# A change to a kernel

A Trainium2 kernel in Tile. Each change is traced through the code before it is run; then its result is given, and at the end why.

## The inputs

From the reference program:

~~~python
D_MODEL = 1024
BATCH = 1
SEQ = 512
DEPTH = 1
MEM_LEN = 256
MLA_HEADS = 8
QK_NOPE = 64
QK_ROPE = 32
V_HEAD = 64
Q_LORA = 256
KV_LORA = 256
ROPE_THETA = 10000.0
Q_BLOCK = 128
S5_GROUP_CH = 16
S5_WIDTH = 512
S5_GROUPS = S5_WIDTH // S5_GROUP_CH
S5_STATE = 64
DT_MIN = 1e-3
DT_MAX = 1e-1
XATTN_HEADS = 4
XATTN_HEAD_DIM = 128
N_EXPERTS = 64
TOP_K = 8
N_EXPERT_GROUPS = 8
TOPK_GROUPS = 4
EXPERT_FF = 256
SHARED_FF = 256
ROUTED_SCALE = 2.5
MOE_BLOCK = 128
LN_EPS = 1e-5
RMS_EPS = 1e-6
DEEPNORM_ALPHA = (2.0 * DEPTH) ** 0.25
DEEPNORM_BETA = (8.0 * DEPTH) ** -0.25
IN_SIZES = (Q_LORA, KV_LORA, QK_ROPE, S5_WIDTH, D_MODEL, D_MODEL)
IN_WIDTH = sum(IN_SIZES)
IN_OFFSETS = tuple(int(v) for v in np.cumsum(IN_SIZES)[:-1])
kernel_name = "hybrid_mla_s5_gated_deepnorm_moe"
_first_inputs = setup_inputs
_narrow_inputs = setup_inputs
~~~

The reference program's inputs, by name, type and shape:

~~~text
x: float32 [1, 512, 1024]
mem: float32 [1, 256, 1024]
positions: int32 [1, 512]
w_in: float32 [1, 1024, 3104]
q_norm_g: float32 [1, 256]
kv_norm_g: float32 [1, 256]
w_uq: float32 [1, 256, 768]
w_ukv: float32 [1, 256, 1024]
w_mla_o: float32 [1, 512, 1024]
s5_a_re: float32 [1, 32, 64]
s5_a_im: float32 [1, 32, 64]
s5_log_dt: float32 [1, 32]
s5_b_re: float32 [1, 32, 64, 16]
s5_b_im: float32 [1, 32, 64, 16]
s5_c_re: float32 [1, 32, 16, 64]
s5_c_im: float32 [1, 32, 16, 64]
s5_d: float32 [1, 512]
w_s5_glu: float32 [1, 512, 2048]
w_out: float32 [1, 1024, 1024]
ln1_g: float32 [1, 1024]
ln1_b: float32 [1, 1024]
mem_ln_g: float32 [1, 1024]
mem_ln_b: float32 [1, 1024]
w_xq: float32 [1, 1024, 512]
w_xkv: float32 [1, 1024, 1024]
w_xo: float32 [1, 512, 1024]
ln2_g: float32 [1, 1024]
ln2_b: float32 [1, 1024]
w_router: float32 [1, 1024, 64]
router_bias: float32 [1, 64]
w_exp_gu: float32 [1, 64, 1024, 512]
w_exp_down: float32 [1, 64, 256, 1024]
w_sh_gu: float32 [1, 1024, 512]
w_sh_down: float32 [1, 256, 1024]
ln3_g: float32 [1, 1024]
ln3_b: float32 [1, 1024]
~~~

## The kernel

This version passes the check below. Parts that the changes do not touch are left out, as marked.

~~~python
import math
from contextlib import ExitStack
import numpy as np
import concourse.bass as bass
from concourse import mybir
from concourse._compat import with_exitstack
from concourse.masks import make_identity
F32 = mybir.dt.float32
F32R = mybir.dt.float32r
F16 = mybir.dt.float16
BF16 = mybir.dt.bfloat16
I32 = mybir.dt.int32
AF = mybir.ActivationFunctionType
OP = mybir.AluOpType
AX = mybir.AxisListType
PSUM = bass.MemoryType.PSUM
DRAM = bass.MemoryType.DRAM
P = 128
T = 512
NT = T // P
D = 1024
KD = D // P
MEM = 256
NMT = MEM // P
HEADS = 8
NOPE = 64
ROPE = 32
VH = 64
QL = 256
KVL = 256
S5W = 512
GI = 16
STEP = 4
CHUNKS = T // STEP
NI = 8
NJ = CHUNKS // NI
XH = 4
NE = 64
NG = 8
TOPK = 8
FF = 256
ALPHA = 2.0 ** 0.25
LN_EPS = 1e-5
RMS_EPS = 1e-6
ROUTED = 2.5
BIG = 1.0e30
OOB = 8192
LAG = 3
WQ = (1, 3)
PRB = 4
GLS = (2, 6, 10, 14, 20, 24, 28, 31)
CAP = 96
O_Q = 0
O_KV = 256
O_KR = 512
O_U = 544
O_GA = 1056
O_GB = 2080
TWO_PI = 2.0 * math.pi
PI_A = 6.28125
PI_B = math.floor((TWO_PI - PI_A) * 2.0 ** 21) / 2.0 ** 21
PI_C = TWO_PI - PI_A - PI_B
MAGIC = 12582912.0
LN2_A = 0.693359375
LN2_B = math.log(2.0) - LN2_A
PI_MAX = 3.1415925
DBG = None
AHEAD = 1500
AH = 4
AD = 4
NX = 4
GX = 3
DROT = ["en", "wraw", "gx", "wraw"]
UPS = (2, 1, 1, 1, 5, 1)
DNS = (0, 2)
AG = 4
NA = 3
MAN = {mybir.EngineType.PE, mybir.EngineType.Activation, mybir.EngineType.DVE}
GB = 55
LASTN = 2
CUT3 = 736
PXB = 4
TPOS = {"end": ((0,0),(0,1),(1,0),(1,1))}
LNP = ("GG","GG","VG","VV")
YAN = {62: 6, 63: 2}
TCK = dict(schedule_with_timeline_sim=True)
@with_exitstack
def layer(ctx, tc, x, mem, positions, w_in, q_norm_g, kv_norm_g, w_uq, w_ukv, w_mla_o,
# ... lines 89 to 92 left out
    V, S, G, PE = nc.vector, nc.scalar, nc.gpsimd, nc.tensor
    def dump(name, ap):
        if DBG is not None and name in DBG:
            nc.sync.dma_start(DBG[name], ap.bitcast(F32) if ap.dtype == F32R else ap)
    const = ctx.enter_context(tc.tile_pool(name="const", bufs=1))
    ring = ctx.enter_context(tc.tile_pool(name="ring", bufs=1))
    keep = ctx.enter_context(tc.tile_pool(name="keep", bufs=1))
    psum = ctx.enter_context(tc.tile_pool(name="psum", bufs=1, space=PSUM))
    dram = ctx.enter_context(tc.tile_pool(name="scratch", bufs=1, space=DRAM))
    def acc(name):
        return psum.tile([P, 512], F32, tag="acc", bufs=3, name=name)
    def fill(name):
        return psum.tile([P, 512], F32, tag="fill", bufs=1, name=name)
    def four(name):
        return [(acc if i < 3 else fill)(f"{name}{i}") for i in range(4)]
    def aux(name):
        return psum.tile([P, 512], F32, tag="aux", bufs=2, name=name)
    def trp(name):
        return psum.tile([P, 512], F32, tag="tr", bufs=2, name=name)
    def load(src, name, shape, place=None, eng=None):
        pool, tag, bufs = place or (ring, "wraw", 2)
        t = pool.tile([P, 2048], F32, tag=tag, bufs=bufs, name=name)
        a, b = shape
        v = t[:, :a * b].rearrange("p (a b) -> p a b", a=a)
        (eng or nc.sync).dma_start(v, src)
        return v
    def hilo(name, shape, place=None):
        a, b = shape
        pool, bufs = place or (ring, 2)
        h = pool.tile([P, 2048], F32R, tag="whi", bufs=bufs, name=name + "h")
        l = pool.tile([P, 2048], F32R, tag="wlo", bufs=bufs, name=name + "l")
        return tuple(z[:, :a * b].rearrange("p (a b) -> p a b", a=a) for z in (h, l))
    def split(h, l, src, eng=None):
        a = S.copy(h, src)
        b = (eng or V).tensor_tensor(l, src, h.bitcast(F32), OP.subtract)
        return a.ins, b.ins
    def weight(src, name, shape, place=None, eng=None, ahead=True):
        r = load(src, name + "r", shape)
        h, l = hilo(name, shape, place)
        with tc.high_priority(offset=AHEAD if ahead else 0):
            split(h, l, r, eng)
        return h, l
    def project(units, outs, lhs, rhs):
        n = sum(z[0].shape[1] for z in units)
        k0 = 0
        for u in units:
            kn = u[0].shape[1]
            for i, o in enumerate(outs):
                for k in range(kn):
                    lh, ll = lhs(i, k0 + k, u[0][:, k], u[1][:, k])
                    rh, rl = rhs(i, k0 + k, u[0][:, k], u[1][:, k])
                    mm3(o, lh, ll, rh, rl, k0 + k == 0, k0 + k == n - 1)
            k0 += kn
    def cols_of(m):
        return slice(m * P, (m + 1) * P)
    def by_weight(i, k, h, l):
        return h[:, cols_of(i)], l[:, cols_of(i)]
    def whole(i, k, h, l):
        return h, l
    def mm3(o, lh, ll, rh, rl, start, stop):
        PE.matmul(o, lh, rh, start=start, stop=False)
        PE.matmul(o, lh, rl, start=False, stop=False)
        PE.matmul(o, ll, rh, start=False, stop=stop)
    def rsqrt(name, v, eps, c=1.0):
        n = v.shape[1]
        w = const.tile([P, 4, 4], F32, tag="rsq", bufs=4, name=name)
# ... lines 159 to 172 left out
    ident = const.tile([P, P], F32, name="ident")
    make_identity(nc, ident)
    one1 = const.tile([1, P], F32, name="one1")
    G.memset(one1, 1.0)
    mix_stack = ExitStack()
    xin = mix_stack.enter_context(tc.tile_pool(name="xin", bufs=1))
# ... lines 179 to 181 left out
    for t in range(NT):
        a = xin.tile([P, D], F32, name=f"x{t}")
# ... lines 184 to 188 left out
    xh = keep.tile([P, KD, T], F32R, tag="big", bufs=2, name="xh")
    xl = keep.tile([P, KD, T], F32R, tag="big", bufs=2, name="xl")
# ... lines 191 to 198 left out
    def w_cols(c0, name, eng=None):
        return [weight(w_inv[:, 4 * q:4 * q + 4, c0:c0 + 512], f"{name}{q}", (4, 512), None, eng) for q in range(2)]
    c2_stack, cf_stack, cq_stack = ExitStack(), ExitStack(), ExitStack()
    c2p = c2_stack.enter_context(tc.tile_pool(name="c2p", bufs=1, side="right"))
    cfp = cf_stack.enter_context(tc.tile_pool(name="cfp", bufs=1, side="right"))
    mla = cq_stack.enter_context(tc.tile_pool(name="mla", bufs=1))
    identb = mla.tile([P, P], BF16, name="identb")
    V.tensor_copy(identb, ident)
    causal = mla.tile([P, P], BF16, name="causal")
# ... lines 208 to 210 left out
    def c2(name, dt=F32):
        return c2p.tile([P, T], dt, tag="c2", bufs=16, name=name)
    rows = cfp.tile([P, 512], F32, tag="m2", bufs=3, name="rows")[:20, :P]
    r0 = 0
    COL = {}
# ... lines 216 to 222 left out
    cols = const.tile([P, 20], F32, name="cols")
    V.tensor_copy(cols, tp[:, :20])
    def col(nm, k):
        return cols[:, COL[nm] + k:COL[nm] + k + 1]
    cf = cfp.tile([P, 4, T], F32, name="cf")
# ... lines 228 to 232 left out
    ssq = const.tile([P, NT, 2], F32, name="ssq")
    pls = four("pl")
    project(wq, pls, lambda i, k, h, l: (xh[:, k, cols_of(i)], xl[:, k, cols_of(i)]), whole)
    for t in range(NT):
        pl = pls[t]
        c = cfp.tile([P, 512], F32, tag="m2", bufs=3, name=f"lat{t}")
# ... lines 239 to 241 left out
        ms = const.tile([P, 2], F32, tag="ms", bufs=2, name=f"ms{t}")
# ... lines 243 to 253 left out
    s5 = s5k.enter_context(tc.tile_pool(name="s5", bufs=1))
    ujs = s5.tile([P, 2 * GI, STEP, 16], F32, tag="uy", name="ujs")
    wu = w_cols(O_U, "wu")
    def reduce_angle(ang, k, turn):
        V.tensor_scalar(k, ang, 1.0 / TWO_PI, turn, OP.mult, OP.add)
        V.tensor_scalar(k, k, MAGIC, None, OP.add)
        V.tensor_scalar(k, k, MAGIC, None, OP.subtract)
        for c in (PI_A, PI_B, PI_C):
            V.scalar_tensor_tensor(ang, k, -c, ang, OP.mult, OP.add)
    nat = s5.tile([P, 4, P], F32, tag="fac", name="nat")[:GI]
    nc.sync.dma_start(nat[:, 0, :], s5_a_re[0].rearrange("(a b) p -> a (b p)", b=2))
    nc.sync.dma_start(nat[:, 1, :], s5_a_im[0].rearrange("(a b) p -> a (b p)", b=2))
    ldt = s5.tile([GI, 2], F32, name="ldt")
# ... lines 267 to 272 left out
    sp = s5.tile([P, 16, GI], F32, name="sp")
    A_R, A_I, DT, MAG, TH, SN, CSN, KK, DEN, NR, T1, T2, CO_R, CO_I = range(14)
    def q(i):
        return sp[:, i, :]
    V.tensor_copy(sp[:, 0:3, :], tp[:, 0:3 * GI].rearrange("p (a b) -> p a b", a=3))
    def expo(v, r, k, p):
        V.tensor_scalar(r, v, -104.0, 89.0, OP.max, OP.min)
        V.tensor_scalar(k, r, 1.0 / math.log(2.0), MAGIC, OP.mult, OP.add)
        V.tensor_scalar(k, k, MAGIC, None, OP.subtract)
# ... lines 282 to 294 left out
    for dst, turn in ((SN, 0.0), (CSN, 0.25)):
        V.tensor_tensor(q(TH), q(A_I), q(DT), OP.mult)
        reduce_angle(q(TH), q(KK), turn)
        V.tensor_scalar(q(TH), q(TH), turn * TWO_PI, PI_MAX, OP.add, OP.min)
        V.tensor_scalar(q(TH), q(TH), -PI_MAX, None, OP.max)
        S.activation(q(dst), q(TH), AF.Sin)
    pw = s5.tile([P, 2, STEP + 1, GI], F32, name="pw")
# ... lines 302 to 318 left out
    tmpc = s5.tile([P, 4 * GI * 2], F32, name="tmpc")
# ... lines 320 to 336 left out
    ap = s5.tile([P, 2, NI + 1, GI], F32, name="ap")
# ... lines 338 to 342 left out
    api = s5.tile([P, 2, 2, GI], F32, name="api")
# ... lines 344 to 346 left out
    braw = s5.tile([P, 2, GI, 16], F32, tag="p2", bufs=1, name="braw")
    nc.sync.dma_start(braw[:, 0], s5_b_re[0].rearrange("(a b) p h -> (b p) a h", b=2))
    nc.sync.dma_start(braw[:, 1], s5_b_im[0].rearrange("(a b) p h -> (b p) a h", b=2))
    tmp3 = s5.tile([P, GI * 16], F32, name="tmp3")
    bb = s5.tile([P, 2, GI, 16], F32, name="bb")
# ... lines 352 to 357 left out
    cst = s5.tile([P, 2, GI, 16], F32, name="cst")
    for c, src in ((0, s5_c_re), (1, s5_c_im)):
        cn = s5.tile([P, 4, 2, 64], F32, tag="tpz", name=f"cn{c}")
# ... lines 361 to 370 left out
    dsb = s5.tile([P, 2 * GI * 16], F32, tag="p2", bufs=1, name="dsb")
    nc.sync.dma_start(dsb[:, :], s5_d[0:1, :].to_broadcast([P, 512]))
    dmask = s5.tile([P, 16], F32, name="dmask")
# ... lines 374 to 379 left out
    U = s5.tile([P, GI, NI, NJ], F32, name="U")
# ... lines 381 to 387 left out
    inv_row = cfp.tile([P, 512], F32, tag="m2", bufs=3, name="inv_row")[:1, :P]
# ... lines 389 to 393 left out
    trn_row = cfp.tile([P, 512], F32, tag="m2", bufs=3, name="trn_row")[:1, :P]
    G.memset(trn_row, 0.0)
    G.memset(trn_row[:, 64:96], 0.25)
    rc = const.tile([P, 2], F32, name="rope_cols")
# ... lines 398 to 401 left out
    cs = mla.tile([P, T], F32, name="cs")
    posi = cfp.tile([P, T], I32, tag="m2", bufs=3, name="posi")
    ang = cfp.tile([P, T], F32, tag="m2", bufs=3, name="ang")
# ... lines 405 to 410 left out
    ph = const.tile([P, 1], F32, name="phase")
    V.tensor_scalar(ph, rc[:, 1:2], TWO_PI, None, OP.mult)
    V.tensor_scalar(ang[h64], ang[h64], ph[h64], PI_MAX, OP.add, OP.min)
    V.tensor_scalar(ang[h64], ang[h64], -PI_MAX, None, OP.max)
    S.activation(cs[h64], ang[h64], AF.Sin)
    dump("cs", cs[h64])
    krr = load(w_inv[:, :, O_KR:O_KR + ROPE], "krr", (KD, ROPE))
    krw = ring.tile([P, 2048], F32R, tag="whi", bufs=2, name="krw")[:, :KD * P].rearrange("p (a b) -> p a b", a=KD)
    split(krw[:, :, 64:96], krw[:, :, 0:32], krr)
    for a, b in ((96, 80), (112, 64), (32, 16), (48, 0)):
        V.tensor_copy(krw[:, :, a:a + 16], krw[:, :, b:b + 16].bitcast(F32))
    pk = aux("pk")
    for k in range(KD):
        PE.matmul(pk, krw[:, k, :], xh[:, k, :], start=(k == 0), stop=False)
        PE.matmul(pk, krw[:, k, :], xl[:, k, :], start=False, stop=(k == KD - 1))
    kr = mla.tile([P, T], F32, name="kr")
    kr2 = cfp.tile([P, T], F32, tag="m2", bufs=3, name="kr2")
# ... lines 428 to 434 left out
    QG = GI // 4
    halves = [slice(0, 64), slice(64, 128)]
    tmp4 = tmp3
    bd = s5.tile([P, 2, QG, 2, STEP, 16], F32, name="bd")
    G.memset(bd, 0.0)
    tzs = [s5.tile([P, 2, STEP, QG, 16], F32, name=f"tz{Q}") for Q in range(4)]
    im01 = s5.tile([P, 2, 2, QG, P], F32, tag="uy", name="im01")
    ims = [im01[:, 0], im01[:, 1]] + [s5.tile([P, 2, QG, P], F32, name=f"im{Q}") for Q in (2, 3)]
    vv = s5.tile([P, 2, GI, NI + 1, NJ], F32, name="vv")
# ... lines 444 to 446 left out
    def factors(Q, p0, a, sign, name, E):
        qs = slice(Q * QG, (Q + 1) * QG)
        w = s5.tile([P, 2, QG, STEP, 16], F32, tag="fac", name=name)
# ... lines 450 to 460 left out
    for Q in range(4):
# ... lines 462 to 466 left out
        for c in range(2):
# ... lines 468 to 470 left out
            (S.copy if c else V.tensor_copy)(ims[Q][:, c], tp.rearrange("p (a b) -> p a b", a=4))
        pkc = aux(f"pkc{Q}")
        kc = pkc[:, :QG * 16].rearrange("p (g h) -> p g h", h=16)
        for g in range(QG):
# ... lines 475 to 477 left out
        ks = s5.tile([P, QG, 16], F32, tag="ks", bufs=2, name=f"ks{Q}")
# ... lines 479 to 489 left out
        for c in range(2):
            pv = aux(f"pv{Q}{c}")
            for k in range(QG):
                PE.matmul(pv[:, k * P:(k + 1) * P], ims[Q][:, c, k, :], U[:, Q * QG + k].rearrange("p i j -> p (i j)"),
                          start=True, stop=True)
            (S.copy if c else V.tensor_copy)(vv[:, c, qs, 1:NI + 1, :], pv.rearrange("p (a i j) -> p a i j", a=4, i=NI))
    tpz = s5.tile([P, 1024], F32, tag="tpz", name="tpz")
    zz = s5.tile([P, 2, GI, NJ], F32, name="zz")
# ... lines 498 to 517 left out
    ys = s5.tile([P, STEP, 2 * GI, 16], F32, tag="uy", name="ys")
# ... lines 519 to 526 left out
    for Q in (3, 0, 1, 2):
        qs = slice(Q * QG, (Q + 1) * QG)
        E = G if Q == 3 else V
# ... lines 530 to 539 left out
    for Q in range(4):
        py = aux(f"py{Q}")
        for k in range(QG):
            o = py[:, k * P:(k + 1) * P]
# ... lines 544 to 550 left out
    def gates():
        sg = []
        for i, c0 in enumerate((O_GA, O_GA + 512, O_GB, O_GB + 512)):
            wg = w_cols(c0, f"wg{i}", G if i in (0,3) else V)
            pg = four(f"pg{i}_")
            project(wg, pg, by_weight, lambda m, k, h, l: (xh[:, k, :], xl[:, k, :]))
            for m in range(4):
                g = c2(f"sg{i}{m}")
                S.activation(g, pg[m], AF.Sigmoid)
                sg.append(g)
        return sg
    sg = gates()
    yT = keep.tile([P, 2, 4, T], F32R, tag="big", bufs=2, name="yT")
# ... lines 564 to 574 left out
    att = at_stack.enter_context(tc.tile_pool(name="att", bufs=1))
    cT = att.tile([P, 2, 4, T], F32R, name="cT")
# ... lines 577 to 580 left out
    r2 = r2_stack.enter_context(tc.tile_pool(name="ring2", bufs=1, side="right"))
# ... lines 582 to 593 left out
    vt = att.tile([P, NT, HEADS * VH], F32, name="vt")
    def value(t):
        pv = acc(f"pvv{t}")
        for k in range(2):
            a, b = (z[:, 1, k].rearrange("p h c -> p (h c)") for z in (kvh, kvl))
            mm3(pv, cT[:, 0, 2 + k, t * P:(t + 1) * P], cT[:, 1, 2 + k, t * P:(t + 1) * P], a, b, k == 0, k == 1)
        S.copy(vt[:, t, :], pv)
    qT, kT = {}, {}
    def query(h):
        pq = acc(f"pq{h}")
        for k in range(2):
            mm3(pq, uh[:, k, h, :], ul[:, k, h, :], cT[:, 0, k, :], cT[:, 1, k, :], k == 0, k == 1)
        a = att.tile([P, T], F32, tag="qh", bufs=5, name=f"qh{h}")
        S.copy(a[0:64], pq[0:64])
        V.tensor_tensor(a[h64], pq[h64], cs[h64], OP.mult)
        qT[h] = a
    def key(h):
        pk = acc(f"pkn{h}")
        for k in range(2):
            a, b = (z[:, 0, k, h:h + 2, :].rearrange("p h c -> p (h c)") for z in (kvh, kvl))
            mm3(pk, a, b, cT[:, 0, 2 + k, :], cT[:, 1, 2 + k, :], k == 0, k == 1)
        for j in range(2):
            a = att.tile([P, T], F32, tag="kh", bufs=5, name=f"kh{h + j}")
            S.copy(a[0:64], pk[j * 64:j * 64 + 64])
            G.tensor_copy(a[h64], kr[h64])
            kT[h + j] = a
    def softmax(pool, name, ps, n, scale, pr):
        st = const.tile([P, 4], F32, tag="sm", bufs=6, name=name)
        V.tensor_reduce(st[:, 0:1], ps, AX.X, OP.max)
        V.tensor_scalar(st[:, 1:2], st[:, 0:1], -scale, None, OP.mult)
        marks[name[:4]] = S.activation(pr, ps, AF.Exp, bias=st[:, 1:2], scale=scale, accum_out=st[:, 2:3]).ins
        V.reciprocal(st[:, 3:4], st[:, 2:3])
        V.tensor_scalar(pr, pr, st[:, 3:4], None, OP.mult)
    aT = keep.tile([P, 2, 4, T], F32R, tag="big", bufs=2, name="aT")
    prs, pts, pos = {}, {}, {}
    def scores(h, qb):
        n = (qb + 1) * P
        ps = acc(f"ps{h}{qb}")
        PE.matmul(ps[:, :n], qT[h][:, qb * P:(qb + 1) * P], kT[h][:, :n], start=True, stop=False)
        PE.matmul(ps[:, n - P:n], identb, causal, start=False, stop=True)
        pr = att.tile([P, T], F32, tag="pr", bufs=PRB, name=f"pr{h}{qb}")
        softmax(att, f"sm{h}{qb}", ps[:, :n], n, 96.0 ** -0.5, pr[:, :n])
        prs[h, qb] = pr
    def turn_probs(h, qb):
        n = (qb + 1) * P
        if qb == 0:
            pts[h] = att.tile([P, NT, NT, P], F32, tag="pt", bufs=2, name=f"pt{h}")
        pr = prs.pop((h, qb))
        tp = trp(f"prT{h}{qb}")
        for kb in range(qb + 1):
            PE.transpose(tp[:, kb * P:(kb + 1) * P], pr[:, kb * P:(kb + 1) * P], ident)
        (S.copy if qb % 2 else V.tensor_copy)(pts[h][:, qb, 0:qb + 1, :], tp[:, :n].rearrange("p (a b) -> p a b", b=P))
    def mixed(h):
        hp, j = h // 2, h % 2
        if j == 0:
            pos[hp] = aux(f"po{hp}")
        pt = pts.pop(h)
        for kb in range(NT):
            PE.matmul(pos[hp][j * 64:j * 64 + 64, kb * P:], vt[:, kb, h * VH:(h + 1) * VH], pt[:, kb:, kb, :],
                      start=(kb == 0), stop=(kb == NT - 1))
        if j == 1:
            split(aT[:, 0, hp], aT[:, 1, hp], pos[hp])
    w_g = w_s5_glu[0].rearrange("(k p) n -> p k n", p=P)
    def glu_weight(mg, val):
        c0 = (0 if val else D) + mg * 512
        return weight(w_g[:, :, c0:c0 + 512], f"wg{val}{mg}", (4, 512), (r2, 1))
    def glu(wg, mg, m, val):
        M = 4 * mg + m
        pg = (fill if val else acc)(f"pgl{val}{M}")
        for k in range(4):
            mm3(pg, wg[0][:, k, cols_of(m)], wg[1][:, k, cols_of(m)], yT[:, 0, k], yT[:, 1, k], k == 0, k == 3)
        if val:
            V.tensor_tensor(sg[8 + M], pg, sg[8 + M], OP.mult)
        else:
            sgl = att.tile([P, T], F32, tag="sgl", bufs=2, name=f"sgl{M}")
            S.activation(sgl, pg, AF.Sigmoid)
            G.tensor_tensor(sg[8 + M], sg[8 + M], sgl, OP.mult)
    zero = mla.tile([P, P], F32, name="zero")
    G.memset(zero, 0.0)
    ysum = [dram.tile([T, D], F32, name=f"ysum{i}") for i in range(NA)]
# ... lines 674 to 676 left out
    with tc.manual_schedule(engines={mybir.EngineType.PE}):
# ... lines 678 to 693 left out
        for i in range(len(steps) + LAG + 1):
            if i < len(steps):
                scores(*steps[i])
                hp, r = i // 8 + 1, i % 8
                if hp < HEADS // 2 and r in (1, 3, 5):
                    (key if r == 5 else query)(2 * hp + (r == 3))
                if i in GLS:
                    glu(wg, n // 4, n % 4, 1)
                    n += 1
                    if n == 4:
                        wg = glu_weight(1, 1)
            if i >= LAG and i - LAG < len(steps):
                turn_probs(*steps[i - LAG])
            d = i - LAG - 1
            if d >= 0 and d % 4 == 3:
                mixed(d // 4)
    r2_stack.close()
# ... lines 711 to 713 left out
    xrp = ctx.enter_context(tc.tile_pool(name="xrp", bufs=1))
    def ybuf(name):
        return xrp.tile([P, D], F32, tag="y", bufs=4, name=name)
    post = po_stack.enter_context(tc.tile_pool(name="post", bufs=1))
    xa_stack = ExitStack()
    xap = xa_stack.enter_context(tc.tile_pool(name="xap", bufs=1))
# ... lines 720 to 724 left out
    def residual(w_list, kn, lh, ll, name, scale):
        for nh in range(2):
            w = w_list(nh)
            pr = four(f"{name}{nh}")
            project(w, pr, lambda t, k, h, l: (lh(k, t), ll(k, t)), whole)
            for t in range(NT):
                V.scalar_tensor_tensor(xr[t][:, nh * 512:(nh + 1) * 512], xr[t][:, nh * 512:(nh + 1) * 512], scale, pr[t],
                                       OP.mult, OP.add)
    def normalize(a, name, apply=True):
        st = const.tile([P, 2, 6], F32, tag="bn", bufs=4, name=name + "s")
        mv = const.tile([P, 2], F32, tag="mv", bufs=4, name=name + "m")
        for j in range(2):
            V.bn_stats(st[:, j, :], a[:, j * 512:(j + 1) * 512])
        V.bn_aggr(mv, st.rearrange("p a b -> p (a b)"))
        r = rsqrt(name, mv[:, 1:2], LN_EPS)
        if not apply:
            return mv[:, 0:1], r
        nb = const.tile([P, 1], F32, tag="nb", bufs=4, name=name + "b")
        V.scalar_tensor_tensor(nb, mv[:, 0:1], -1.0, r, OP.mult, OP.mult)
        S.activation(a, a, AF.Identity, scale=r, bias=nb)
    def transposed(a, name, g, b, h, l, pool):
        for q in range(2):
            tp = trp(f"{name}T{q}")
            tf = pool.tile([P, 4, P], F32, tag="tf", bufs=2, name=f"{name}f{q}")
            for k in range(4):
                kk = 4 * q + k
                PE.transpose(tp[:, k * P:(k + 1) * P], a[:, kk * P:(kk + 1) * P], ident)
            for k in range(4):
                kk = 4 * q + k
                S.activation(tf[:, k, :], tp[:, k * P:(k + 1) * P], AF.Identity, scale=col(g, kk), bias=col(b, kk))
            V.tensor_copy(h[:, 4 * q:4 * q + 4, :], tf)
            V.tensor_tensor(l[:, 4 * q:4 * q + 4, :], tf, h[:, 4 * q:4 * q + 4, :].bitcast(F32), OP.subtract)
    def affine(E, a, m, r, g, b, name):
        if E is V:
            V.scalar_tensor_tensor(a, a, m, g, OP.subtract, OP.mult)
            return V.scalar_tensor_tensor(a, a, r, b, OP.mult, OP.add).ins
        nb = const.tile([P, 1], F32, tag="nb", bufs=4, name=name + "b")
        V.scalar_tensor_tensor(nb, m, -1.0, r, OP.mult, OP.mult)
        S.activation(a, a, AF.Identity, scale=r, bias=nb)
        G.tensor_tensor(a, a, g, OP.mult)
        return G.tensor_tensor(a, a, b, OP.add).ins
# ... lines 766 to 781 left out
    def affine_rows(g, b, scale, name, pool):
        o = []
        for i, src in enumerate((g, b)):
            t = pool.tile([P, D], F32, tag="gb", bufs=2, name=f"{name}{i}")
            nc.sync.dma_start(t, src[0:1, :].to_broadcast([P, D]))
            if scale != 1.0:
                G.tensor_scalar(t, t, scale, None, OP.mult)
            o.append(t)
        return o
    w_o = w_mla_o[0].rearrange("(k p) n -> p k n", p=P)
    mh, ml = [], []
    for mg in range(2):
        wa = weight(w_o[:, :, mg * 512:(mg + 1) * 512], f"wo{mg}", (4, 512))
        for m in range(4):
            M = 4 * mg + m
# ... lines 797 to 801 left out
            mx = xap.tile([P, T], F32, tag="qx", bufs=4, name=f"mx{M}")
# ... lines 803 to 807 left out
    mmT = xap.tile([P, 2, KD, MEM], F32R, tag="mmT", name="mmT")
    for t in range(NMT):
        a = post.tile([P, D], F32, tag="gb", bufs=2, name=f"mem{t}")
# ... lines 811 to 818 left out
    ering = ctx.enter_context(tc.tile_pool(name="ering", bufs=1, side="right"))
    x1h = keep.tile([P, KD, T], F32R, tag="big", bufs=2, name="x1h")
    x1l = keep.tile([P, KD, T], F32R, tag="big", bufs=2, name="x1l")
# ... lines 822 to 827 left out
    def gx_half(name):
        return plc.tile([P, 4, 512], F32, tag="gx", bufs=GX, name=name)
    def fetch_gu(e, eng=nc.sync):
        w_gu = w_exp_gu[0, e].rearrange("(p k) n -> p k n", k=KD)
        if e < 2:
            g = [gx_half(f"eg{e}z{z}") for z in range(2)]
        else:
            pool, tag = ((ering, "ew"), (ering, "ew"), (keep, "big"), (keep, "big"))[(e - 2) % 4]
            a = pool.tile([P, KD, 512], F32R, tag=tag, bufs=2, name=f"eg{e}").bitcast(F32)
            g = [a[:, 4 * z:4 * z + 4] for z in range(2)]
        for z in range(2):
            eng.dma_start(g[z], w_gu[:, 4 * z:4 * z + 4, :])
        rgu[e] = g
    def fetch_d(e, eng=nc.sync):
        src = w_exp_down[0, e].rearrange("(p k) n -> p k n", k=2)
        pl = DROT[e % len(DROT)]
        if pl == "gx":
            v = gx_half(f"ed{e}").rearrange("p a b -> p (a b)").rearrange("p (a b) -> p a b", a=2)
            eng.dma_start(v, src)
            rd[e] = v
        else:
            rd[e] = load(src, f"ed{e}", (2, 1024), (ering, "en", 1) if pl == "en" else None, eng)
    fetch_d(0)
    w_kv = w_xkv[0].rearrange("(k p) n -> p k n", p=P)
    def w_half(src, n0, name, eng=None, ahead=True):
        return [weight(src[:, 4 * q:4 * q + 4, n0:n0 + 512], f"{name}{q}", (4, 512), None, eng, ahead)
                for q in range(2)]
    kx = xap.tile([P, XH, MEM], F32, name="kx")
    vx = xap.tile([P, NMT, 512], F32, name="vx")
# ... lines 857 to 869 left out
    def q_head(m):
        pq = acc(f"pxq{m}")
        for k in range(KD):
            mm3(pq, w[k // 4][0][:, k % 4, cols_of(m)], w[k // 4][1][:, k % 4, cols_of(m)], x1h[:, k, :], x1l[:, k, :],
                k == 0, k == KD - 1)
        a = xap.tile([P, T], F32, tag="qx", bufs=4, name=f"qx{m}")
        S.copy(a, pq)
        qx.append(a)
    ohl = xap.tile([P, 2, XH, T], F32R, tag="mmT", name="ohl")
    oh, ol = ([ohl[:, z, m] for m in range(XH)] for z in range(2))
    psx, prx, ptx = {}, {}, {}
    def x_scores(m):
        for tt in range(2):
            ps = psx[m, tt] = (fill if m == 3 and tt else acc)(f"pxs{m}{tt}")
            for j in range(2):
                t = 2 * tt + j
                PE.matmul(ps[:, j * MEM:(j + 1) * MEM], qx[m][:, cols_of(t)], kx[:, m, :], start=True, stop=True)
            for j in range(2):
                pr = prx[m, 2 * tt + j] = xap.tile([P, MEM], F32, tag="prx", bufs=PXB, name=f"prx{m}{2 * tt + j}")
                softmax(post, f"smx{m}{2 * tt + j}", ps[:, j * MEM:(j + 1) * MEM], MEM, 128.0 ** -0.5, pr)
    def x_turn(m):
        pt = ptx[m] = xap.tile([P, NMT, T], F32, tag="ptx", bufs=2, name=f"ptx{m}")
        for tt in range(2):
            tp = trp(f"pxT{m}{tt}")
            for j in range(2):
                pr = prx.pop((m, 2 * tt + j))
                for b in range(NMT):
                    PE.transpose(tp[:, (2 * b + j) * P:(2 * b + j + 1) * P], pr[:, b * P:(b + 1) * P], ident)
            (S.copy if tt else V.tensor_copy)(pt[:, :, 2 * tt * P:(2 * tt + 2) * P],
                                              tp.rearrange("p (b j) -> p b j", b=NMT))
    def x_mixed(m):
        po = aux(f"pxo{m}")
        for b in range(NMT):
            PE.matmul(po, vx[:, b, cols_of(m)], ptx[m][:, b, :], start=(b == 0), stop=(b == NMT - 1))
        split(oh[m], ol[m], po)
# ... lines 905 to 917 left out
    BATCH = 8
    def onehot(posn, name, c=CAP):
        oh_ = plc.tile([P, NT, P], F16, tag="onehot", bufs=4, name=name)[:, :, :c]
        V.tensor_tensor(oh_, iota[:, :c].unsqueeze(1).to_broadcast([P, NT, c]), posn.to_broadcast([P, NT, c]),
                        OP.is_equal)
        return oh_
    def place_of(pi_, j, e, oh_=None, a=0, b=5):
        if oh_ is None:
            oh_ = onehot(posh[:, :, e:e + 1], f"oneh{e}")
        for t in range(NT):
            m = PE.matmul(pi_[:CAP, 5 * j + a:5 * j + b], oh_[:, t, :], vals[:, t, e, a:b], start=(t == 0),
                          stop=(t == NT - 1))
        return m.ins
    def placed(pi_, n, io, wo, name, c=CAP):
        pv = pi_[:c, 0:5 * n].rearrange("p (e c) -> p e c", c=5)
        f = plc.tile([P, 8, 5], F32, tag="fi", bufs=2, name=name)[:c, :n]
        if io is not None:
            V.tensor_copy(f[:, :, 0:2], pv[:, :, 0:2])
            marks["idx"] = V.scalar_tensor_tensor(io, f[:, :, 0], float(T), f[:, :, 1], OP.add, OP.add).ins
        if wo is not None:
            V.tensor_copy(f[:, :, 2:5], pv[:, :, 2:5])
            V.scalar_tensor_tensor(wo, f[:, :, 4], 1.0 / 2048, f[:, :, 3], OP.mult, OP.add)
            V.scalar_tensor_tensor(wo, wo, 1.0 / 2048, f[:, :, 2], OP.mult, OP.add)
    def gather(xg, ix):
        return G.indirect_dma_start(out=xg, out_offset=None, in_=x2d[:, :],
                                    in_offset=bass.IndirectOffsetOnAxis(ap=ix, axis=0), bounds_check=T - 1,
                                    oob_is_err=False).ins
    def halves_of(e, z, eng=None, after=None):
        h, l = hilo(f"eg{e}{z}", (4, 512))
        for j in range(2):
            with tc.issue_after(after[j]) if after else ExitStack():
                split(h[:, 2 * j:2 * j + 2], l[:, 2 * j:2 * j + 2], rgu[e][z][:, 2 * j:2 * j + 2], eng)
        wsp[e, z] = h, l
    def turn(e):
        xg = xgs[e % NX]
        h, l = (moe.tile([P, KD, CAP], F32R, tag=f"xg{z}", bufs=2, name=f"xg{z}{e}") for z in "hl")
        for z in range(2):
            tp = trp(f"xgT{e}{z}")
            for k in range(4):
                m_ = PE.transpose(tp[:, k * CAP:(k + 1) * CAP], xg[:CAP, 4 * z + k::KD], ident[:CAP, :CAP])
            split(h[:, 4 * z:4 * z + 4, :], l[:, 4 * z:4 * z + 4, :],
                  tp[:, 0:4 * CAP].rearrange("p (a b) -> p a b", a=4))
        xgt[e] = h, l
        return m_.ins
    def gate_up(e, z):
        if z == 0:
            pgus[e] = (acc if e % 2 else fill)(f"pgu{e}")
        (h, l), (wh, wl) = xgt[e], wsp.pop((e, z))
        for k in range(4):
            kq = 4 * z + k
            mm3(pgus[e][:CAP], h[:, kq, :], l[:, kq, :], wh[:, k, :], wl[:, k, :], kq == 0, kq == KD - 1)
    def gated(p, name, c=CAP):
        h = moe.tile([P, FF], F32, tag="h", bufs=2, name=f"h{name}")[:c]
        S.activation(h, p[:c, 0:FF], AF.Silu)
        V.tensor_tensor(h, p[:c, FF:], h, OP.mult)
        return h
    def turned(h, name, c=CAP):
        tp = trp(f"hT{name}")
        for k in range(2):
            PE.transpose(tp[:, k * c:(k + 1) * c], h[:, k::2], ident[:c, :c])
        hT_ = moe.tile([P, 2, P], F32, tag="hT", bufs=2, name=f"hT{name}")[:, :, :c]
        S.copy(hT_, tp[:, 0:2 * c].rearrange("p (a b) -> p a b", a=2))
        return hT_
    def scatter(y, ix, ya):
        marks["scatter"] = G.indirect_dma_start(out=ya[:, :], out_offset=bass.IndirectOffsetOnAxis(ap=ix, axis=0),
                             in_=y, in_offset=None, bounds_check=T - 1, oob_is_err=False, compute_op=OP.add).ins
    def half_down(y, hT_, wd, w, nh, name):
        c = y.shape[0]
        po = acc(f"pd{name}{nh}")[:c]
        for k in range(2):
            PE.matmul(po, hT_[:, k, :], wd[:, k], start=(k == 0), stop=(k == 1))
        o = y[:, nh * 512:(nh + 1) * 512]
        if nh:
            S.activation(o, po, AF.Copy, scale=w)
        else:
            V.tensor_scalar(o, po, w, None, OP.mult)
    def down(hT_, wd, e):
        y = ybuf(f"y{e}")[:CAP]
        for nh in range(2):
            half_down(y, hT_, wd[:, :, nh * 512:(nh + 1) * 512], ws[:, e:e + 1], nh, e)
        scatter(y, idx[:, e:e + 1], ysum[e % NA if e < NE - LASTN else 0])
    def past():
        n_over = nc.values_load(over[0:1, 0:1], min_val=0, max_val=4 * NE)
        with tc.For_i(0, n_over, 1):
            sm_ = lambda name, shape, dt=F32: moe.tile([P] + shape, dt, tag="o" + name, bufs=1, name="o" + name)
# ... lines 1003 to 1017 left out
            pcol = sm_("pcol", [NT, 1], F16)
            V.tensor_scalar(pcol[:, :, 0], posh[:, :, bass.ds(e, 1)].rearrange("p t o -> p (t o)"), offs, None,
                            OP.subtract)
            vcol = sm_("vcol", [NT, 5], F16)
            V.tensor_copy(vcol, vals[:, :, bass.ds(e, 1), :].rearrange("p t o c -> p t (o c)"))
            oh_ = onehot(pcol, "oneo", P)
            po = trp("oidx")
            for t in range(NT):
                PE.matmul(po[:, 0:5], oh_[:, t, :], vcol[:, t, :], start=(t == 0), stop=(t == NT - 1))
            ix, wo = sm_("ix", [1], I32), sm_("wo", [1])
            placed(po, 1, ix, wo, "fo", P)
            xg = ybuf("oxg")
            V.memset(xg, 0.0)
# ... lines 1031 to 1062 left out
    for q_ in range(2):
        r = load(w_sg[:, 4 * q_:4 * q_ + 4, :], f"wsg{q_}", (4, 512))
        z = ering.tile([P, KD, 512], F32R, tag="ew", bufs=2, name=f"wsgu{q_}")
# ... lines 1066 to 1070 left out
    wrr = post.tile([P, KD, NE], F32, tag="tf", bufs=2, name="wrr")
    G.dma_start(wrr, w_router[0].rearrange("(k p) e -> p k e", p=P))
    wrt = post.tile([P, KD, P], F32R, name="wrt")
    split(wrt[:, :, 0:NE], wrt[:, :, NE:2 * NE], wrr)
    x2h = keep.tile([P, KD, T], F32R, tag="big", bufs=2, name="x2h")
    x2l = keep.tile([P, KD, T], F32R, tag="big", bufs=2, name="x2l")
    x2d = dram.tile([T, D], F32, name="x2d")
    g2, b2 = affine_rows(ln2_g, ln2_b, 1.0, "ln2", post)
    pxr = {}
    def attended(t, nh, k0=0, k1=XH):
        if k0 == 0:
            pxr[t, nh] = (fill if t == 1 and nh else acc)(f"pxr{t}{nh}")
        po = pxr[t, nh]
        for k in range(k0, k1):
            mm3(po, oh[k][:, cols_of(t)], ol[k][:, cols_of(t)], wx[nh][0][:, k], wx[nh][1][:, k], k == 0, k == XH - 1)
        if k1 == XH:
            o = xr[t][:, nh * 512:(nh + 1) * 512]
            with tc.issue_after(marks["rsqrt"]) if t else ExitStack():
                V.scalar_tensor_tensor(o, o, ALPHA, po, OP.mult, OP.add, accum_out=st2[:, t, nh:nh + 1])
    st2 = post.tile([P, NT, 5], F32, name="st2")
    def second_norm(t):
        a = xr[t]
        s0, s1, mn, qs, m = (st2[:, t, i:i + 1] for i in range(5))
        V.tensor_scalar(mn, s0, s1, -1.0 / D, OP.add, OP.mult)
        sq = xap.tile([P, D], F32, tag="ptx", bufs=2, name=f"sq{t}")
        S.activation(sq, a, AF.Square, bias=mn, accum_out=qs)
        r = rsqrt(f"x2_{t}", qs, LN_EPS, 1.0 / D)
        V.tensor_scalar(m, mn, -1.0, None, OP.mult)
        for z in range(2):
            zs = slice(z * 512, (z + 1) * 512)
            marks[LNE[t][z]] = affine(LNE[t][z], a[:, zs], m, r, g2[:, zs], b2[:, zs], f"x2_{t}{z}")
        nc.sync.dma_start(x2d[cols_of(t), :], a)
    def second_turn(t, z):
        tp = trp(f"x2_{t}T{z}")
        for k in range(4):
            PE.transpose(tp[:, cols_of(k)], xr[t][:, cols_of(4 * z + k)], ident)
        marks["h"] = split(x2h[:, 4 * z:4 * z + 4, cols_of(t)], x2l[:, 4 * z:4 * z + 4, cols_of(t)],
                           tp.rearrange("p (a b) -> p a b", a=4))[0]
    def logits(z):
        zs = slice(z * 256, (z + 1) * 256)
        for k in range(KD):
            PE.matmul(plog[:, zs], wrt[:, k, :], x2h[:, k, zs], start=(k == 0), stop=False)
            PE.matmul(plog[:, zs], wrt[:, k, :], x2l[:, k, zs], start=False, stop=(k == KD - 1))
    sh_gu = [(z, k0, m) for z in range(2) for k0 in (0, 4) for m in range(4)]
    def shared_up(n):
        for _ in range(n):
            z, k0, m = sh_gu.pop(0)
            zs = slice(z * 256, (z + 1) * 256)
            for k in range(4):
                h, l = (y[:, k, cols_of(m)] for y in wsg[k0 // 4])
                mm3(pg[m][:, zs], h, l, x2h[:, k0 + k, zs], x2l[:, k0 + k, zs], k0 + k == 0, k0 + k == KD - 1)
    sh_d = [(t, nh) for t in range(NT) for nh in range(2)]
    def shared_down(n):
        for _ in range(n):
            t, nh = sh_d.pop(0)
            po = acc(f"psd{t}{nh}")
            for k in range(2):
                PE.matmul(po, shT[:, k, cols_of(t)], wdr[:, k, nh * 512:(nh + 1) * 512], start=(k == 0), stop=(k == 1))
            o = xr[t][:, nh * 512:(nh + 1) * 512]
            V.scalar_tensor_tensor(o, o, ALPHA, po, OP.mult, OP.add)
            if nh == 1:
                nc.sync.dma_start(ysum[0][cols_of(t), :], xr[t])
    LNE = [[(G, V)[c == "V"] for c in w] for w in LNP]
    with tc.manual_schedule(engines={mybir.EngineType.PE}):
        attended(0, 0, 0, 2)
        attended(0, 1, 0, 2)
        x_turn(2)
        x_mixed(2)
        x_turn(3)
        attended(0, 0, 2, 3)
        attended(0, 1, 2, 3)
        x_mixed(3)
        attended(1, 0, 0, 3)
        attended(1, 1, 0, 3)
        for t in range(NT):
            for nh in range(2):
                if t < 2:
                    attended(t, nh, 3, XH)
                    continue
                attended(t, nh, 0, 2)
                for z in TPOS.get((t, nh), ()):
                    second_turn(*z)
                attended(t, nh, 2, XH)
            second_norm(t)
        xa_stack.close()
        plc = ctx.enter_context(tc.tile_pool(name="plc", bufs=1, side="right"))
        fetch_gu(0)
        fetch_d(1)
        sel_stack = ExitStack()
        rt = sel_stack.enter_context(tc.tile_pool(name="rt", bufs=1, side="right"))
        def r4(name, n=NE, dt=F32):
            return rt.tile([P, NT, n], dt, name=name)
        bias = rt.tile([P, NE], F32, name="bias")
        nc.sync.dma_start(bias, router_bias[0:1, :].to_broadcast([P, NE]))
        with tc.issue_after(marks[G]):
            tri = rt.tile([P, P], BF16, name="tri")
            G.memset(tri, 0.0)
            G.affine_select(out=tri, in_=tri, compare_op=OP.is_ge, fill=1.0, base=0, pattern=[[-1, P]], channel_multiplier=1)
            ones = rt.tile([P, P], BF16, name="ones")
            G.memset(ones, 1.0)
            ii = rt.tile([P, NE], F32, name="ii")
            G.tensor_tensor(ii, ident[:, 0:64], ident[:, 64:128], OP.add)
            iota = plc.tile([P, P], F16, name="iota")
            G.iota(iota, [[1, P]], base=1, channel_multiplier=0, allow_small_or_imprecise_dtypes=True)
            vals = plc.tile([P, NT, NE, 5], F16, name="vals")
            G.iota(vals[:, :, :, 0], [[0, NT], [0, NE]], base=0, channel_multiplier=1, allow_small_or_imprecise_dtypes=True)
            for t in range(NT):
                G.memset(vals[:, t, :, 1], float(P * t - T))
            ebk = plc.tile([P, NE], F32, name="ebk")
            G.iota(ebk, [[-1, NE]], base=NE, channel_multiplier=0, allow_small_or_imprecise_dtypes=True)
        for z in TPOS["end"]:
            second_turn(*z)
        pg = four("psg")
        plog = aux("plog")
        logits(0)
        shared_up(UPS[0])
        second_turn(2, 0)
        second_turn(2, 1)
        shared_up(UPS[1])
        second_turn(3, 0)
        second_turn(3, 1)
        shared_up(UPS[2])
        logits(1)
        warm = rt.tile([1, 1], F32, name="warm")
        with tc.issue_after(marks["h"]):
            marks["warm"] = S.activation(warm, ident[0:1, 0:1], AF.Sigmoid).ins
        lg = post.tile([P, T], F32, tag="tf", bufs=2, name="lg")
        marks["lg"] = S.copy(lg, plog).ins
        shared_up(UPS[3])
        ps = aux("plogT")
        for t in range(NT):
            PE.matmul(ps[:, t * NE:(t + 1) * NE], lg[:, cols_of(t)], ii, start=True, stop=True)
        po_stack.close()
        xgp = ctx.enter_context(tc.tile_pool(name="xgp", bufs=1))
        xgs = []
        for i in range(NX):
            a = xgp.tile([P, D], F32, name=f"xg{i}")
            G.memset(a, 0.0)
            xgs.append(a)
        shT = xgp.tile([P, 2, 512], F32, name="shT")
        sc = r4("sc")
        marks["sc"] = S.activation(sc, ps[:, :NT * NE].rearrange("p (t e) -> p t e", t=NT), AF.Sigmoid).ins
        sel = r4("sel")
        V.tensor_tensor(sel, sc, bias.unsqueeze(1).to_broadcast([P, NT, NE]), OP.add)
        dump("sel", sel)
        sg8 = sel.rearrange("p t (g c) -> p (t g) c", c=8)
        gsc = r4("gsc", NG)
        g1, g2, g3 = (rt.tile([P, NT * NG, 4], F32, name=f"two{i}") for i in range(3))
        V.tensor_tensor(g1, sg8[:, :, 0:4], sg8[:, :, 4:8], OP.max)
        V.tensor_tensor(g2, sg8[:, :, 0:4], sg8[:, :, 4:8], OP.min)
        for n in (2, 1):
            a, b = g1[:, :, 0:n], g1[:, :, n:2 * n]
            V.tensor_tensor(g3[:, :, 0:n], a, b, OP.min)
            V.tensor_tensor(g2[:, :, 0:n], g2[:, :, 0:n], g2[:, :, n:2 * n], OP.max)
            V.tensor_tensor(g2[:, :, 0:n], g2[:, :, 0:n], g3[:, :, 0:n], OP.max)
            V.tensor_tensor(a, a, b, OP.max)
        V.tensor_tensor(gsc.rearrange("p t g -> p (t g)").unsqueeze(2), g1[:, :, 0:1], g2[:, :, 0:1], OP.add)
        top = r4("top", 8)
        grep = r4("grep", NG)
        for t in range(NT):
            V.max(top[:, t, :], gsc[:, t, :])
        V.memset(top[:, :, 4:8], 4.0 * BIG)
        for t in range(NT):
            V.match_replace(grep[:, t, :], top[:, t, :], gsc[:, t, :], -3.0 * BIG)
        gneg = r4("gneg", NG)
        V.tensor_scalar(gneg, grep, -2.0 * BIG, -2.0 * BIG, OP.is_ge, OP.mult)
        gnb = gneg.rearrange("p t g -> p (t g)").unsqueeze(2).to_broadcast([P, NT * NG, 8])
        V.tensor_tensor(sg8, sg8, gnb, OP.add)
        rep_ = r4("rep")
        for t in range(NT):
            V.max(top[:, t, :], sel[:, t, :])
            V.match_replace(rep_[:, t, :], top[:, t, :], sel[:, t, :], -4.0 * BIG)
        msk = r4("msk", dt=BF16)
        V.tensor_scalar(msk, rep_, -3.0 * BIG, None, OP.is_lt)
        shared_up(UPS[4])
        pp = aux("ppos")
        for t in range(NT):
            o = pp[:, t * NE:(t + 1) * NE]
            for u in range(t):
                PE.matmul(o, ones, msk[:, u, :], start=(u == 0), stop=False)
            PE.matmul(o, tri, msk[:, t, :], start=(t == 0), stop=True)
        pc = aux("pcnt")
        for t in range(NT):
            PE.matmul(pc[:, :NE], ones, msk[:, t, :], start=(t == 0), stop=(t == NT - 1))
        posh = plc.tile([P, NT, NE], F16, name="posh")
        V.scalar_tensor_tensor(posh, pp[:, :NT * NE].rearrange("p (t e) -> p t e", t=NT), 1.0, msk, OP.add, OP.mult)
        idx = plc.tile([P, NE], I32, name="idx")[:CAP]
        ws = plc.tile([P, NE], F32, name="ws")[:CAP]
        ohs = [onehot(posh[:, :, e:e + 1], f"oneh{e}") for e in range(4)]
        shared_up(UPS[5])
        pi_ = aux("pidxs0")
        for e in range(4):
            place_of(pi_, e, e, ohs[e], 0, 2)
        placed(pi_, 4, idx[:, 0:4], None, "fis0")
        for e in range(AH):
            marks["gather"] = gather(xgs[e][:CAP], idx[:, e:e + 1])
        shared_up(len(sh_gu))
        for m in range(2):
            S.activation(shT[:, m, :], pg[m], AF.Silu)
            with tc.issue_after(marks["idx"]):
                V.tensor_tensor(shT[:, m, :], pg[2 + m], shT[:, m, :], OP.mult)
        halves_of(0, 0, V, (marks["warm"], marks["lg"]))
        halves_of(0, 1, G, (marks["sc"], marks["sc"]))
        fetch_gu(1)
        with tc.issue_after(marks["gather"]):
            for e in range(2, AG + 1):
                fetch_gu(e, G)
            for e in range(2, AD):
                fetch_d(e, nc.sync)
        with tc.issue_after(marks["idx"]):
            wgt = r4("wgt")
            V.tensor_tensor(wgt, sc, msk, OP.mult)
            wsum = rt.tile([P, NT], F32, name="wsum")
            V.tensor_reduce(wsum, wgt, AX.X, OP.add)
            V.reciprocal(wsum, wsum)
            V.tensor_scalar(wsum, wsum, ROUTED, None, OP.mult)
            V.tensor_tensor(wgt, wgt, wsum.unsqueeze(2).to_broadcast([P, NT, NE]), OP.mult)
            for i in range(3):
                V.tensor_copy(vals[:, :, :, 2 + i], wgt)
                if i < 2:
                    V.tensor_tensor(wgt, wgt, vals[:, :, :, 2 + i], OP.subtract)
                    V.tensor_scalar(wgt, wgt, 2048.0, None, OP.mult)
            cnt = plc.tile([P, NE], F32, name="cnt")
            S.copy(cnt, pc[:, :NE])
            rem = plc.tile([P, NE], F32, name="rem")
            V.tensor_scalar(rem, cnt, -float(CAP), 0.0, OP.add, OP.max)
            nblk = rt.tile([P, 4, NE], F32, name="nblk")
            for i in range(4):
                V.tensor_scalar(nblk[:, i], rem, P * i + 0.5, None, OP.is_gt)
            nsum = rt.tile([P, 1], F32, name="nsum")
            V.tensor_reduce(nsum, nblk.rearrange("p a e -> p (a e)"), AX.X, OP.add)
            over = plc.tile([P, 1], I32, name="over")
            V.tensor_copy(over, nsum)
        sel_stack.close()
        moe = ctx.enter_context(tc.tile_pool(name="moe", bufs=1))
        shared_down(DNS[0])
        turn(0)
        shared_down(DNS[1])
        pi_ = aux("pidxw0")
        for e in range(4):
            place_of(pi_, e, e, ohs[e], 2, 5)
        placed(pi_, 4, None, ws[:, 0:4], "fiw0")
        pi_ = aux("pidxs4")
        for e in range(4):
            place_of(pi_, e, e + 4)
        placed(pi_, 4, idx[:, 4:8], ws[:, 4:8], "fis4")
    hs = {}
    ya, early = [], []
    with tc.manual_schedule(engines=MAN):
        for e in range(NE):
            if 0 < e < NE - AG:
                fetch_gu(e + AG)
            if e + AD < NE:
                fetch_d(e + AD)
            if e + AH < NE:
                gather(xgs[(e + AH) % NX][:CAP], idx[:, e + AH:e + AH + 1])
            gate_up(e, 0)
            if e:
                hts[e - 1] = turned(hs.pop(e - 1), e - 1)
            if e + 1 < NE:
                halves_of(e + 1, 0)
            gate_up(e, 1)
            if e + 1 < NE:
                turn(e + 1)
            hs[e] = gated(pgus.pop(e), e)
            if e == 0:
                shared_down(len(sh_d))
            if e + 1 < NE:
                halves_of(e + 1, 1)
            if e:
                down(hts.pop(e - 1), rd.pop(e - 1), e - 1)
            b0, j = e - e % BATCH + BATCH, e % BATCH
            if b0 < NE and j < BATCH // 2:
                if j == 0:
                    pi_ = aux(f"pidx{e}")
                for z in (2 * j, 2 * j + 1):
                    place_of(pi_, z, b0 + z)
                if j == BATCH // 2 - 1:
                    placed(pi_, BATCH, idx[:, b0:b0 + BATCH], ws[:, b0:b0 + BATCH], f"fi{e}")
            if e == NE - 2:
                for i, name in enumerate("21"):
                    a = keep.tile([P, KD, T], F32R, tag="big", bufs=2, name=f"ya{name}").bitcast(F32)
                    ya.append(a.rearrange("p a b -> p (a b)").rearrange("p (t d) -> p t d", t=NT))
                    early += [(i, t) for t in range(NT)]
            for _ in range(YAN.get(e, 0)):
                i, t = early.pop(0)
                with tc.issue_after(marks["scatter"]):
                    G.dma_start(ya[i][:, t], ysum[2 - i][cols_of(t), :])
            if e == GB:
                grow = gx_half("grow")[0:1].rearrange("p a b -> p (a b)")
                nc.sync.dma_start(grow[:, 0:D], ln3_g)
                nc.sync.dma_start(grow[:, D:], ln3_b)
                gb3 = gx_half("gb3").rearrange("p a b -> p (a b)")
            if GB < e <= GB + 4:
                z = e - GB - 1
                po = aux(f"pgb{z}")
                PE.matmul(po, one1, grow[:, z * 512:(z + 1) * 512], start=True, stop=True)
                S.copy(gb3[:, z * 512:(z + 1) * 512], po)
        e = NE - 1
        down(turned(hs.pop(e), e), rd.pop(e), e)
    for t in range(NT):
        V.tensor_tensor(ya[0][:, t], ya[0][:, t], ya[1][:, t], OP.add)
    ga, ba = (gb3[:, z * D:(z + 1) * D] for z in range(2))
    past()
    yb = []
    for t in range(NT):
        yb.append(ybuf(f"yb{t}"))
        nc.sync.dma_start(yb[t], ysum[0][t * P:(t + 1) * P, :])
    st = const.tile([P, NT, 4], F32, name="st3")
    sq = ring.tile([P, 2048], F32, tag="wraw", bufs=2, name="sq3")
    for t in range(NT):
        y = yb[t]
        sm, mn, qs, mp = (st[:, t, i:i + 1] for i in range(4))
        V.scalar_tensor_tensor(y, y, 1.0, ya[0][:, t], OP.mult, OP.add, accum_out=sm)
        V.tensor_scalar(mn, sm, -1.0 / D, None, OP.mult)
        V.tensor_scalar(mp, sm, 1.0 / D, None, OP.mult)
        S.activation(sq[:, 0:D], y, AF.Square, bias=mn, accum_out=qs)
        r = rsqrt(f"ln3_{t}", qs, LN_EPS, 1.0 / D)
        for E, z in ((V, slice(0, CUT3)), (G, slice(CUT3, D))):
            affine(E, y[:, z], mp, r, ga[:, z], ba[:, z], f"ln3_{t}")
        nc.sync.dma_start(out[0, t * P:(t + 1) * P, :], y)
_INS = ["x", "mem", "positions", "w_in", "q_norm_g", "kv_norm_g", "w_uq", "w_ukv", "w_mla_o", "s5_a_re", "s5_a_im",
        "s5_log_dt", "s5_b_re", "s5_b_im", "s5_c_re", "s5_c_im", "s5_d", "w_s5_glu", "w_out", "ln1_g", "ln1_b",
        "mem_ln_g", "mem_ln_b", "w_xq", "w_xkv", "w_xo", "ln2_g", "ln2_b", "w_router", "router_bias", "w_exp_gu",
        "w_exp_down", "w_sh_gu", "w_sh_down", "ln3_g", "ln3_b"]
def kernel(**inputs):
    import concourse.bacc as bacc
    import concourse.tile as tile
    from concourse.bass_utils import run_bass_kernel_spmd
    nc = bacc.Bacc("TRN2", target_bir_lowering=False, num_devices=1)
    arrays, args = {}, []
    for name in _INS:
        a = np.ascontiguousarray(inputs[name])
        arrays[f"in_{name}_dram"] = a
        args.append(nc.dram_tensor(f"in_{name}_dram", a.shape, mybir.dt.from_np(a.dtype), kind="ExternalInput").ap())
    args.append(nc.dram_tensor("out_0_dram", (1, T, D), F32, kind="ExternalOutput").ap())
    with tile.TileContext(nc, **TCK) as tc:
        layer(tc, *args)
    r = run_bass_kernel_spmd(nc, [arrays], core_ids=[0])
    return r.results[0]["out_0_dram"]
~~~

## The check

Each version is built for the chip and then run in the instruction-level simulator with its race detector on. The run must end, and the outputs must be finite and agree with the reference within bounds. A version can fail by a data race, a semaphore race, a deadlock, NaN or inf, wrong values, a read of memory that it has not written, or a refusal by the build. The simulator fills memory that was never written with NaN and refuses most reads of bytes that still belong to an earlier tile. Tile gives a tile its slot at its first write; tiles of one tag take their slots in the order in which the code first writes them, while other ready work may be reordered; a deadlock over slots is found when the kernel is built.

## Change 1, to the kernel above

~~~diff
--- before.py
+++ after.py
@@ -1314,7 +1314,7 @@
         for e in range(4):
             place_of(pi_, e, e + 4)
         placed(pi_, 4, idx[:, 4:8], ws[:, 4:8], "fis4")
-    hs = {}
+    hs, ohn = {}, {}
     ya, early = [], []
     with tc.manual_schedule(engines=MAN):
         for e in range(NE):
@@ -1330,6 +1330,10 @@
             if e + 1 < NE:
                 halves_of(e + 1, 0)
             gate_up(e, 1)
+            for z in sorted(ohn):
+                place_of(pi_, z, b0 + z, ohn.pop(z))
+                if z == BATCH - 1:
+                    placed(pi_, BATCH, idx[:, b0:b0 + BATCH], ws[:, b0:b0 + BATCH], f"fi{e}")
             if e + 1 < NE:
                 turn(e + 1)
             hs[e] = gated(pgus.pop(e), e)
@@ -1340,13 +1344,11 @@
             if e:
                 down(hts.pop(e - 1), rd.pop(e - 1), e - 1)
             b0, j = e - e % BATCH + BATCH, e % BATCH
-            if b0 < NE and j < BATCH // 2:
-                if j == 0:
-                    pi_ = aux(f"pidx{e}")
-                for z in (2 * j, 2 * j + 1):
-                    place_of(pi_, z, b0 + z)
-                if j == BATCH // 2 - 1:
-                    placed(pi_, BATCH, idx[:, b0:b0 + BATCH], ws[:, b0:b0 + BATCH], f"fi{e}")
+            if b0 < NE and j == 0:
+                pi_ = aux(f"pidx{e}")
+            if b0 < NE:
+                for z in range(3 * j, min(3 * j + 3, BATCH)):
+                    ohn[z] = onehot(posh[:, :, b0 + z:b0 + z + 1], f"oneh{b0 + z}")
             if e == NE - 2:
                 for i, name in enumerate("21"):
                     a = keep.tile([P, KD, T], F32R, tag="big", bufs=2, name=f"ya{name}").bitcast(F32)
~~~

### Trace

1. Hunks, in diff order.
 - Hunk 1: `hs, ohn = {}, {}` adds a Python dict for one-hot tiles.
 - Hunk 2: after `gate_up(e, 1)` and before `turn(e + 1)`, a loop over `sorted(ohn)` issues `place_of(pi_, z, b0 + z, ohn.pop(z))`, and `placed(...)` when `z == BATCH - 1`. It touches PSUM tag "aux" (2 slots), tags "onehot" (4) and "fi" (2), `vals`, `idx` and `ws`.
 - Hunk 3: at the end of the trip, the old two-per-trip `place_of` and the `placed` at j == 3 go. In their place `pi_ = aux(...)` is made at j == 0, and up to three `onehot` tiles per trip are written from `posh`.

2. Which trips make which one-hots? `range(3 * j, min(3 * j + 3, BATCH))` gives z = 0,1,2 at j = 0; z = 3,4,5 at j = 1; z = 6,7 at j = 2; and `range(9, 8)`, empty, at j = 3. For j = 4..7 the start is 12..21 and the stop is 8, also empty. All eight z appear once per batch. For e = 56..63, b0 = 64 and `if b0 < NE` is false, so nothing is made.

3. Are the names used in hunk 2 bound, and with the right values? At e = 0 `ohn` is empty, so `b0` is not evaluated. At e = 1 the dict holds 0,1,2. `b0` still carries the value from e = 0, which is 0 - 0 + 8 = 8, because its assignment comes later in the trip. Trip e = 2 consumes 3,4,5 and trip e = 3 consumes 6,7, both with b0 = 8. In the middle, e = 24 makes experts 32,33,34 with b0 = 32; e = 25 consumes them with b0 = 32, and e = 27 finishes. The last batch is made at e = 48,49,50 and consumed at 49,50,51 with b0 = 56. Experts 8..63 are covered, and 0..7 come from the code before the loop. `sorted` returns a list, so popping from the dict inside the loop raises nothing. Each key is consumed before another batch can reuse it.

4. Does `pi_` name the correct tile throughout? It is rebound only at j == 0, at e = 0, 8, ..., 48. Its writes fall at j = 1, 2, 3, and `placed` reads it at j = 3. At e = 8 nothing is left in `ohn`, so no late `place_of` can land in the new tile. Before the loop `pi_` is "pidxs4", already read by `placed(pi_, 4, ..., "fis4")`. The tile is now first written one trip after the `aux` call. The other "aux" writers in the loop are `pgb0..3` at e = 56..59, after the last `pidx48` is read at e = 51. The order of first writes in the tag is therefore pidx0, pidx8, ..., pidx48, pgb0..3, each with a slot whose reader precedes it.

5. Does accumulation in the pidx bank stay correct? `place_of` writes `pi_[:CAP, 5 * j:5 * j + 5]` with start at t == 0 and stop at t == 3. The Trainium skill's page on PSUM says that a start clears the has-written bits over the whole bank in the quadrants written, but not the data. Each four-matmul group closes before the next starts, as one `place_of` call runs all four t. Clearing the bits of finished columns 0..4 while columns 5..9 begin leaves their data. Between trips other matmuls go to acc, fill and tr slots, which are other banks. Columns 0..39 are all written by z = 7, and `placed` reads `pi_[:c, 0:40]`, with c = 96 rows, exactly those written.

6. Could the four one-hot slots deadlock? The pre-loop `ohs` (experts 0..3) are last read by the "pidxw0" calls, and experts 4..7 by the "pidxs4" calls; all precede the loop. Call the slots s0..s3.
 - End of e = 0: experts 8,9,10 take s0,s1,s2, three of four.
 - e = 1: PE reads all three in the new loop. At its end VectorE writes 11,12,13 into s3,s0,s1.
 - e = 2: PE reads those. At its end 14,15 take s2,s3.
 - e = 3: PE reads those, and nothing more is written until e = 8.

 Every reuse waits for matmuls issued earlier in the code. A trip never has more than three unread one-hots, below the four slots. No wait points forward in the code.

7. Could the manual orders of PE and DVE form a cycle? Under `MAN`, PE, Activation and DVE keep code order. In trip e, PE runs `gate_up(e, 0)`, `turned(e - 1)`, `gate_up(e, 1)`, the new `place_of` calls, then `turn(e + 1)`. The `place_of` matmuls wait on one-hots that DVE issues at the end of trip e - 1. DVE in trip e reaches `placed` after the subtraction in `halves_of(e + 1, 0)`, and waits on PE's last `place_of`. That sits behind `gate_up(e, 1)`, whose weights come from `halves_of(e, 1)` in trip e - 1 and whose `xgt` from `turn(e)` in trip e - 1. The subtraction in `halves_of(e + 1, 0)` reuses a "whi"/"wlo" slot read by `gate_up(e, 0)`, earlier on PE. All edges point backwards, so the graph has no cycle here.

8. Does `idx` arrive before its readers? `placed` at e = 3 writes `idx[:, 8:16]`. The first use is `gather(..., idx[:, 8:9])` at e = 4, since e + AH = 8. At e = 11 it writes 16..23, first used at e = 12. At e = 51 it writes 56..63, first used at e = 52. `ws[:, 8:9]` is first read by `down(..., 8)` at e = 9. The write comes earlier inside trip 3 than in the old code, so no reader is overtaken. Gather is on GpSimd, outside `MAN`, yet its read of `idx` is a tracked dependency on the VectorE write.

9. Can the early one-hots read unwritten `posh` or change expert? `posh` is written whole before the loop. The tile `onehot(posh[:, :, b0 + z:b0 + z + 1])` uses the column `place_of(pi_, z, b0 + z, ...)` pairs with `vals[:, t, b0 + z, 0:5]`. `vals[..., 2:5]` is filled by the weight block before the loop. Index and weight belong to the same expert, and column block z decodes into `idx[:, b0 + z]`.

10. Are the moved operands legal, and is there a bank collision? `onehot` is a VectorE compare over SBUF into F16 [128, 4, 96]. The matmul takes F16 operands from SBUF and writes fp32 to PSUM, 5 columns at 96 rows. `placed` reads one PSUM input per VectorE copy. VectorE's read of the pidx bank follows PE's last write there, and PE next writes a "tr" bank in `turn(e + 1)`. The Trainium skill's PSUM page makes the bank and quadrant the unit of collision, and these banks differ. No tile size or buffer count grew.

11. Do neighbours lose a wait? The removed end-of-trip `place_of` followed `down`; the matmuls now precede `turn(e + 1)`, which has its own dependency on the gathered `xgs`. `placed` uses "fi" slots alternately, and its VectorE readers are in order with a dependency on each write. The left-out part of `past` runs after the loop and is not affected by `ohn`, which is empty by then.

12. Weighing. No trip leaves a one-hot unread, a column unwritten or an index late. The riskiest new access is PE's read of a one-hot made a trip earlier with slots rotating under it. It is closed by the four-slot count in step 6, and by `b0` being reassigned only after the consuming loop. The forecast is that the version builds and matches the reference.

Verdict before the run: it passes the check (chance of passing: 94 in 100).

### Result

The version passed the check.

## Why change 1 passed

A near version read memory that it had not written, or went out of bounds:

~~~text
RuntimeError: Attempt to read data for sbuf tensor idx_4566 (id: 458) accessed memory that's potentially conflicting with
  - wg11h_2388 (line 122, id: 210)
~~~

From that version to this one:

~~~diff
--- before.py
+++ after.py
@@ -1347,6 +1347,6 @@
             if b0 < NE and j == 0:
                 pi_ = aux(f"pidx{e}")
-            if b0 < NE and j < BATCH // 2:
-                for z in (2 * j, 2 * j + 1):
+            if b0 < NE:
+                for z in range(3 * j, min(3 * j + 3, BATCH)):
                     ohn[z] = onehot(posh[:, :, b0 + z:b0 + z + 1], f"oneh{b0 + z}")
             if e == NE - 2:
~~~

The batch of indices must be finished one trip before its first reader. Near its start, after the two fetches, trip e = 4 runs `gather(xgs[(e + AH) % NX][:CAP], idx[:, e + AH:e + AH + 1])`, which reads column 8 before the new `place_of` loop of the same trip. `range(3 * j, min(3 * j + 3, BATCH))` makes one-hots 0-2, 3-5 and 6-7 at j = 0, 1, 2. They are consumed at j = 1, 2, 3, so `placed` writes `idx[:, 8:16]` in trip 3, ahead of that gather.

The near version's `(2 * j, 2 * j + 1)` under `j < BATCH // 2` made 6 and 7 at j = 3. Its `z == BATCH - 1` call to `placed` therefore ran in trip 4, after the gather. In code order column 8 then had no earlier writer, so nothing could make the gather wait. The message fits: a read of `idx` met bytes last belonging to `wg11h`. It names neither column nor instruction; the trip-4 gather is the likely reader, since the other loop reader, `scatter`, comes later. The rule comes from the code's order and the checker's message. In the original kernel, one-hot and matmul shared a trip, so two per trip still finished at j = 3. The three one-hots per trip also fit the four `onehot` slots.

On a chip. No chip run of this version is shown, and a pass in the simulator leaves that open.

The trace in hindsight. The forecast was right. Step 8 decided it: `placed` at e = 3 writes columns 8 to 15 and the first gather of column 8 is at e = 4, with the same one-trip margin at 11/12 and 51/52. Step 2's count, empty at j = 3, supplies that margin. Step 12 ranks the one-hot slot rotation as the riskiest access, while the near run broke on the index deadline. The pass, build included, settles the slot and engine-order doubts of steps 6 and 7.

To carry over. When work split over loop trips is delayed by one trip, recount the trip in which its last piece is written against the first reader, including a reader placed earlier in the same trip's code.
